# A change to a kernel

A Trainium2 kernel in Tile. Each change is traced through the code before it is run; then its result is given, and at the end why.

## The inputs

From the reference program:

~~~python
D_MODEL = 1024
BATCH = 1
SEQ = 1024
DEPTH = 1
GRID_W = 64
CTX_LEN = 256
HEAD_DIM = 64
N_Q_HEADS = 8
N_KV_HEADS = 2
GROUP = N_Q_HEADS // N_KV_HEADS
WINDOW = 128
BLOCK = 128
ROPE_THETA = 10000.0
N_FOURIER_GROUPS = 4
FOURIER_GROUP_CH = 128
FOURIER_W = N_FOURIER_GROUPS * FOURIER_GROUP_CH
Q_W = N_Q_HEADS * HEAD_DIM
KV_W = N_KV_HEADS * HEAD_DIM
IN_W = Q_W + 2 * KV_W + FOURIER_W + 2 * D_MODEL
D_FF = 2816
CONV_WIDTH = 3
EPS = 1e-6
NEG = -1e30
kernel_name = "hybrid_swa_fnet_convffn_dit_block"
_drawn_inputs = setup_inputs
def setup_inputs(seed: int = 0) -> dict:
    key = jax.random.key(seed)
    ks = jax.random.split(key, 19)
    f32 = jnp.float32
    D = D_MODEL
    def nrm(k, shape, s):
        return jax.random.normal(k, shape, f32) * s
    return {
        'x': nrm(ks[0], (BATCH, SEQ, D), 1.0),
        'c': nrm(ks[1], (BATCH, D), 1.0),
        'ctx': nrm(ks[2], (BATCH, CTX_LEN, D), 1.0),
        'c_ctx': nrm(ks[3], (D,), 1.0),
        'w_mod': nrm(ks[4], (DEPTH, D, 6 * D), 0.5 * D ** -0.5),
        'b_mod': nrm(ks[5], (DEPTH, 6 * D), 0.01),
        'g_pre1': 1.0 + nrm(ks[6], (DEPTH, D), 0.05),
        'g_post1': 1.0 + nrm(ks[7], (DEPTH, D), 0.05),
        'g_pre2': 1.0 + nrm(ks[8], (DEPTH, D), 0.05),
        'g_post2': 1.0 + nrm(ks[9], (DEPTH, D), 0.05),
        'w_in': nrm(ks[10], (DEPTH, D, IN_W), D ** -0.5),
        'sink': nrm(ks[11], (DEPTH, N_Q_HEADS), 0.5),
        'w_pa': nrm(ks[12], (DEPTH, Q_W, D), Q_W ** -0.5),
        'w_pf': nrm(ks[13], (DEPTH, FOURIER_W, D), FOURIER_W ** -0.5),
        'w_out': nrm(ks[14], (DEPTH, D, D), D ** -0.5),
        'w_up': nrm(ks[15], (DEPTH, D, 2 * D_FF), D ** -0.5),
        'conv_w': nrm(ks[16], (DEPTH, CONV_WIDTH, D_FF), CONV_WIDTH ** -0.5),
        'conv_b': nrm(ks[17], (DEPTH, D_FF), 0.01),
        'w_down': nrm(ks[18], (DEPTH, D_FF, D), D_FF ** -0.5),
    }
def setup_inputs(seed=0):
    import zlib
    import numpy as np
    out = dict(_drawn_inputs(seed))
    spreads = {}
    factors = {'b_mod': 3.678,
     'g_pre1': 3.364,
     'g_post1': 3.702,
     'g_pre2': 2.998,
     'g_post2': 3.798,
     'sink': 64.0,
     'conv_b': 28.297}
    for name, (base, spread) in spreads.items():
        noise = np.random.default_rng([zlib.crc32(name.encode()), seed]).standard_normal(out[name].shape)
        drawn = base * np.exp(spread * noise) if base else spread * noise
        out[name] = __import__('jax').numpy.asarray(drawn.astype(out[name].dtype))
    for name, factor in factors.items():
        out[name] = (out[name] * factor).astype(out[name].dtype)
    return out
~~~

## The kernel

This version passes the check below. Parts that the changes do not touch are left out, as marked.

~~~python
import math
from contextlib import ExitStack
import numpy as np
import concourse.bass as bass
import concourse.tile as tile
from concourse import mybir
from concourse._compat import with_exitstack
F = mybir.dt.float32
R = mybir.dt.float32r
AF = mybir.ActivationFunctionType
ALU = mybir.AluOpType
AX = mybir.AxisListType
P = 128
D = 1024
# ... lines 15 to 17 left out
KT = D // P
NH, NKV, HD, GRP = 8, 2, 64, 4
FF = 2816
# ... lines 21 to 30 left out
def block_kernel(ctx: ExitStack, tc: tile.TileContext, t: dict, out: bass.AP, dbg: dict):
    nc = tc.nc
    PSUM = bass.MemoryType.PSUM
    def pool(name, bufs=1, side=None, space=None):
# ... lines 35 to 39 left out
        return tc.alloc_tile_pool(name=name, bufs=bufs, reuse_waits="tile", **kw) if space != bass.MemoryType.DRAM else tc.alloc_tile_pool(name=name, bufs=bufs, space=space)
# ... lines 41 to 45 left out
    def s(name, dtype=F):
        return spool.tile([P, 512], dtype, tag="s", name=name, bufs=40)
    load = nc.sync.dma_start
    store = nc.sync.dma_start
    copy = nc.scalar.copy
    def tt(out, a, b, op, eng=None):
        return (eng or nc.vector).tensor_tensor(out=out, in0=a, in1=b, op=op)
    def add(out, a, b, eng=None):
        return tt(out, a, b, ALU.add, eng)
    def sub(out, a, b, eng=None):
        return tt(out, a, b, ALU.subtract, eng)
    def mul(out, a, b, eng=None):
        return tt(out, a, b, ALU.mult, eng)
    def split(hi, lo, src, lo_eng=None):
        copy(hi, src)
        sub(lo, src, fbits(hi), lo_eng)
    def mm3(ps, a, b, start, stop):
        (ah, al), (bh, bl) = a, b
        nc.tensor.matmul(ps, ah, bh, start=start, stop=False, skip_group_check=True)
        nc.tensor.matmul(ps, ah, bl, start=False, stop=False, skip_group_check=True)
        nc.tensor.matmul(ps, al, bh, start=False, stop=stop, skip_group_check=True)
    ident = const.tile([P, P], F, name="ident")
    load(out=ident, in_=t["ident"])
    ones = const.tile([P, P], F, name="ones")
    nc.vector.memset(ones, 1.0)
    vec = const.tile([P, VROWS], F, name="vec")
    sv = const.tile([P, 16], F, name="sv")
    ax = const.tile([P, 2, KT], F, name="ax")
    sx = const.tile([P, 2, KT], F, name="sx")
    a2 = const.tile([P, KT], F, name="a2")
    s2 = const.tile([P, KT], F, name="s2")
# ... lines 77 to 79 left out
    sga_d, sgf_d = dscr("sga_d", [D, S]), dscr("sgf_d", [D, S])
    mf_d = dscr("mf_d", [D, S])
    x1_d = dscr("x1_d", [S, D])
    gt_d = dscr("gt_d", [2, P, D])
    small = pool("small", 1, side="left")
    def tiny(name, n, bufs=4, dtype=F):
        return small.tile([P, n], dtype, tag=f"ty{n}", name=name, bufs=bufs)
    def rstd_of(parts, name, fill=None):
        v = tiny(f"v{name}", 1, 16)
        add(v, parts[:, 0:1], parts[:, 1:2])
        nc.vector.tensor_scalar(out=v, in0=v, scalar1=1.0 / D, scalar2=EPS, op0=ALU.mult, op1=ALU.add)
# ... lines 91 to 97 left out
        nc.vector.scalar_tensor_tensor(out=n1, in0=r, scalar=v, in1=r, op0=ALU.mult, op1=ALU.mult)
        nc.vector.tensor_scalar(out=n1, in0=n1, scalar1=-0.5, scalar2=1.5, op0=ALU.mult, op1=ALU.add)
        r2 = tiny(f"r2{name}", 1, 16)
        mul(r2, r, n1)
        return r2
    def rstd_steps(parts, name):
        v, sq, r, n1, r2 = (tiny(f"{n}{name}", 1, 16) for n in ("v", "sq", "r", "n1", "r2"))
        def one():
            add(v, parts[:, 0:1], parts[:, 1:2])
            nc.vector.tensor_scalar(out=v, in0=v, scalar1=1.0 / D, scalar2=EPS, op0=ALU.mult, op1=ALU.add)
            nc.scalar.activation(out=sq, in_=v, func=AF.Sqrt)
        def two():
            nc.vector.reciprocal(out=r, in_=sq)
            nc.vector.scalar_tensor_tensor(out=n1, in0=r, scalar=v, in1=r, op0=ALU.mult, op1=ALU.mult)
            nc.vector.tensor_scalar(out=n1, in0=n1, scalar1=-0.5, scalar2=1.5, op0=ALU.mult, op1=ALU.add)
            mul(r2, r, n1)
        return one, two, r2
    def transpose8(xn, psf, name):
        res = []
        for kh in range(2):
            pt = psf(f"pt{name}{kh}")
            for k in range(4):
                nc.tensor.transpose(pt[:, k * P:(k + 1) * P], xn[kh][:, k * P:(k + 1) * P], ident)
            res.append(pt)
        return res
    MOV = {"P1": "B11", "P2": "B21", "P3": "B22", "P4": "T4n", "P5": "T1", "P6": "T2", "P7": "T3"}
    OPS = ("B11", "B21", "T2", "T1", "T3", "T4n", "B22")
    def hb_tiles(hp, ops, n, ta="ha", tb="hb"):
        res = {}
        for o in ops:
            a = [hp.tile([P, 3, 512], R, tag=ta, name=f"{o}a{i}", bufs=n) for i in range(2)]
            b = [hp.tile([P, 1, 512], R, tag=tb, name=f"{o}b{i}", bufs=n) for i in range(2)]
            res[o] = list(zip(a, b))
        return res
    def hb_puts(hb, o, srcs, eng=None):
        for i, ks in ((0, slice(0, 3)), (1, slice(3, 4))):
            for c, src in srcs.items():
                split(*(x[i][:, :, c * P:(c + 1) * P] for x in hb[o]), src.rearrange("p (k n) -> p k n", k=4)[:, ks, :], eng)
    def hb_part(hb, o, cs, k0, k1, eng=None):
        for c, src in cs.items():
            for i, (a, b) in enumerate(((0, 3), (3, 4))):
                a, b = max(a, k0), min(b, k1)
                if a < b:
                    split(*(x[i][:, a - 3 * i:b - 3 * i, c * P:(c + 1) * P] for x in hb[o]),
                          src[:, a * P:b * P].rearrange("p (k n) -> p k n", n=P), eng)
    def moving(hb):
        return {o: [[a[:, 0, :], a[:, 1, :], a[:, 2, :], b[:, 0, :]] for a, b in hb[o]] for o in hb}
    START = [(j, p) for p in ("P1", "P2", "P5", "P6", "P7") for j in range(3)] + [(0, "P4"), (0, "P3")]
    STA = {"P1": "A11", "P2": "A12", "P3": "S4", "P4": "A22", "P5": "S1", "P6": "S2", "P7": "S3"}
    BANK = {"P1": "X", "P6": "X", "P7": "X", "P4": "X", "P5": "Y", "P3": "Y", "P2": "Z"}
    FIRST = {"P1", "P5", "P2"}
    def wino_items(n, start=()):
        items = list(start)
        for i in range(n + 1):
            for p in ("P1", "P2", "P4", "P3", "P6", "P5", "P7"):
                j = i - 1 if p in ("P4", "P3") else i
# ... lines 154 to 161 stand in the diff
            ld, _, nm, _, nk = pairs[j]
            parts = ld[p]
            w = nk * P
            if len(parts) == 1:
                st[j][STA[p]] = s(f"r{p}_{nm}")[:, :w]
                load(out=st[j][STA[p]], in_=parts[0])
                return
            if 2 * w <= 512:
                both = s(f"b{p}_{nm}", R)
                st[j][p] = both[:, :w], both[:, w:2 * w]
            else:
                st[j][p] = s(f"h{p}_{nm}", R)[:, :w], s(f"l{p}_{nm}", R)[:, :w]
            for x, src in zip(st[j][p], parts):
                load(out=fbits(x), in_=src)
        def do_load(j, keys=("A11", "A21", "A12", "A22")):
            ld, _, nm, _, nk = pairs[j]
            for k in keys:
                if k not in st[j]:
                    st[j][k] = s(f"{k}_{nm}")[:, :nk * P]
                    ld(k, st[j][k])
        def do_add(j, o):
            d, nm, w = st[j], pairs[j][2], pairs[j][4] * P
            if o in d:
# ... lines 185 to 200 stand in the diff
            nm, w = pairs[j][2], pairs[j][4] * P
            st[j][p] = (s(f"h{p}_{nm}", R)[:, :w], s(f"l{p}_{nm}", R)[:, :w])
            split(*st[j][p], st[j][STA[p]], eng)
            if not ready(j):
                rest(j)
        def rest(j):
            if "P1" in st[j] and "S3" in st[j]:
                do_add(j, "S2")
                if "P2" in st[j]:
                    do_add(j, "S4")
        def do_mm(j, p, ks=None):
            d, (_, _, nm, hb, nk) = st[j], pairs[j]
            b = BANK[p]
            if p in FIRST and not (ks and ks[0]):
                d[b] = psf(f"{b}_{nm}")
            hi, lo = d[p]
            bh, bl = hb[MOV[p]]
            for k in ks or range(nk):
                mm3(d[b], (hi[:, k * P:(k + 1) * P], lo[:, k * P:(k + 1) * P]), (bh[k], bl[k]),
                    p in FIRST and k == 0, k == nk - 1)
        def do_evac(j, p):
            d, ev, nm = st[j], pairs[j][1], pairs[j][2]
            if p in ("P1", "P6", "P7"):
                d["s" + p] = s(f"sn{p}_{nm}")
                copy(d["s" + p], d["X"])
            q = {"P2": (11, "Z", "sP1"), "P3": (12, "Y", "sP6"), "P4": (21, "X", None), "P7": (22, "Y", "sP7")}.get(p)
            return ev(q[0], d[q[1]], d.get(q[2])) if q else None
        def do_hi(j, p):
            if p in st[j] or ("half", p) in st[j]:
                return
            nm, w = pairs[j][2], pairs[j][4] * P
            st[j]["half", p] = (s(f"h{p}_{nm}", R)[:, :w], s(f"l{p}_{nm}", R)[:, :w])
            copy(st[j]["half", p][0], st[j][STA[p]])
        def do_lo(j, p):
            if p in st[j]:
                return
            st[j][p] = hi, lo = st[j].pop(("half", p))
            sub(lo, st[j][STA[p]], fbits(hi))
# ... lines 239 to 243 left out
        def flush(k):
            fns = due.pop(k, [])
            for fn in fns:
                for n, f in fn() or ():
                    if n:
                        at_item(k + n, f)
                    else:
                        fns.append(f)
        def ahead(k):
            for i in range(k + 1, min(k + 12, m)):
                j, p = items[i]
                if ready(j):
                    if i <= k + (9 if len(pairs[j][0][p]) == 1 else 6) and (j, p) not in seen["l"]:
# ... lines 257 to 261 left out
            for i in range(k + 1, min(k + 6, m)):
                j = items[i][0]
                if not ready(j) and j not in seen["a"]:
                    seen["a"].add(j)
                    do_add(j, "S1")
                    do_add(j, "S3")
                    rest(j)
            for n, fn in ((4, do_lo), (5, do_hi)):
                for i in range(k + 1, min(k + n, m)):
                    if fn is do_lo and ("half", items[i][1]) not in st[items[i][0]] and items[i][1] not in st[items[i][0]]:
                        do_hi(*items[i])
                    fn(*items[i])
        def run2(k0, k1):
            for k in range(k0, k1):
                for h in hooks.get(k, ()):
# ... lines 277 to 279 left out
                j, p = items[k]
                do_mm(j, p)
                d, ev, nm = st[j], pairs[j][1], pairs[j][2]
                if p in ("P1", "P6", "P7"):
                    d["s" + p] = s(f"sn{p}_{nm}")
                    copy(d["s" + p], d["X"])
                    if ready(j):
                        at_item(k + 1, lambda ev=ev, q={"P1": 11, "P6": 12, "P7": 22}[p], x=d["s" + p]: ev(q, None, x))
                q = {"P2": (11, "Z", "sP1"), "P3": (12, "Y", "sP6"), "P4": (21, "X", None), "P7": (22, "Y", "sP7")}.get(p)
# ... lines 289 to 292 left out
        m = len(items)
        def lead(k):
            for ahead, what in ((11, "l"), (5, "a"), (3, "c")):
                if 0 <= k + ahead < m:
                    j, p = items[k + ahead]
# ... lines 298 to 302 left out
                    elif j not in seen[what]:
# ... lines 304 to 306 left out
                        else:
                            do_add(j, "S1")
                            do_add(j, "S3")
                            rest(j)
        def main(k):
            do_mm(*items[k])
            with tc.high_priority(offset=300):
                post[k + 1] = do_evac(*items[k])
            after(k)
        def after(k):
            for fn in later.pop(k, ()):
                fn()
            if post.get(k):
                fn = post.pop(k)()
                if fn:
                    later.setdefault(k + 2, []).append(fn)
        def run(k0, k1):
            for k in range(k0, k1):
                for h in hooks.get(k, ()):
                    h()
                lead(k)
                if k >= 0:
                    main(k)
            if k1 == m:
                after(m)
        def mm(k, ks=None):
            do_mm(*items[k], ks)
        def evac(k, late=False):
            post[k + 1] = do_evac(*items[k])
            if not late:
                after(k)
        def evac2(k):
            do_evac(*items[k])
        if slots:
            return run2, ahead, flush, due, do_load, do_conv, do_add, mm, evac2, st
        return run, lead, main, do_load, do_conv, do_add, mm, evac, after, st
    psA = pool("psA", 1, space=PSUM)
    def ps(name):
        return psA.tile([P, 512], F, tag="ps", name=name, bufs=8)
    for r0 in range(0, VROWS, P):
        nr = min(P, VROWS - r0)
        vt = s(f"vt{r0}")
        load(out=vt[:nr, :P], in_=t["vecs"][r0:r0 + nr, :])
        pv = ps(f"pv{r0}")
        nc.tensor.transpose(pv[:, :nr], vt[:nr, :P], ident[:nr, :nr])
        copy(vec[:, r0:r0 + nr], pv[:, :nr])
    nc.scalar.activation(out=sv, in_=vec[:, VC:VC + 16], func=AF.Sigmoid)
    nc.scalar.activation(out=small.tile([P, 1], F, name="warm"), in_=sv[:, 0:1], func=AF.Sqrt, scale=0.0)
    mul(sv, sv, vec[:, VC:VC + 16])
    hbp = pool("hb1", 1, side="right")
    hb = hb_tiles(hbp, ("B11", "T1"), 4, "ga", "gb")
    misc = pool("miscW", 1, side="left")
    sv32 = misc.tile([P, KT, 32], F, name="sv32")
    nc.vector.memset(sv32, 0.0)
    nc.vector.tensor_copy(sv32[:, :, 0:2], sv.rearrange("p (c k) -> p k c", c=2))
    sel = misc.tile([P, 2], F, name="sel")
    nc.vector.tensor_reduce(out=sel, in_=ident.rearrange("p (g c) -> p c g", g=4)[:, 0:2, :], op=ALU.add, axis=AX.X)
    x_in = t["x"]
    w_mod = t["w_mod"]
    hraw = {}
    def wm_load(k, c0):
        wm = misc.tile([P, 512], F, tag="wm", name=f"wm{c0}_{k}", bufs=6)
        load(out=wm, in_=w_mod[k * P:(k + 1) * P, c0:c0 + 512])
        return wm
    xs, wms = {}, {}
    junk = misc.tile([P, 512], F, tag="junk", name="junk")
    def x_load(tk):
        xs[tk] = [s(f"x{tk}{i}") for i in range(2)]
        for i in range(2):
            load(out=xs[tk][i], in_=x_in[tk * P:(tk + 1) * P, i * 512:(i + 1) * 512])
    def wm_quarter(a, q, k):
        load(out=a.rearrange("p (w c) -> p w c", w=2),
             in_=w_mod[k * P:(k + 1) * P, :2 * D].rearrange("p (w c) -> p w c", w=2)[:, :, q * 256:(q + 1) * 256])
    def wm_stage(q):
        for k in range(KT):
            i = q % 2 * 8 + k
            if i == 15:
                a = misc.tile([P, 512], F, tag="wm", name=f"wm{q}", bufs=6)
            else:
                if i % 3 == 0:
                    st_.append(hbp.tile([P, 3, 512], F, tag="ha", name=f"ws{q}{i}", bufs=10))
                a = st_[-1][:, i % 3, :]
            wms[q, k] = a
            wm_quarter(a, q, k)
    st_ = []
    def x_square(tk):
        if tk % 2 == 0:
            xss[tk] = tiny(f"ss{tk}", 4, 16)
        ss = xss[tk - tk % 2]
        for i in range(2):
            nc.scalar.activation(out=junk, in_=xs[tk][i], func=AF.Square, accum_out=ss[:, tk % 2 * 2 + i:tk % 2 * 2 + i + 1])
    xss, xr_ = {}, {}
    def x_norm(tk, fill=()):
# ... lines 400 to 406 left out
        nc.vector.tensor_scalar(out=v, in0=v, scalar1=1.0 / D, scalar2=EPS, op0=ALU.mult, op1=ALU.add)
# ... lines 408 to 410 left out
        mul(n1, r, r)
        mul(n1, n1, v)
        between()
        nc.vector.tensor_scalar(out=n1, in0=n1, scalar1=-0.5, scalar2=1.5, op0=ALU.mult, op1=ALU.add)
        mul(r, r, n1)
        for t_ in range(2):
            xr_[tk + t_] = r[:, t_:t_ + 1]
        for f in fill:
            f()
    def x_scale(tk, h, eng):
        if eng is None:
            nc.scalar.activation(out=xs[tk][h], in_=xs[tk][h], func=AF.Identity, scale=xr_[tk])
        else:
            eng.tensor_scalar(out=xs[tk][h], in0=xs[tk][h], scalar1=xr_[tk], scalar2=1.0, op0=ALU.mult, op1=ALU.mult)
    def affine(out, src, kh, eng, ks):
        for k in ks:
            a, b = ax[:, 0, kh * 4 + k:kh * 4 + k + 1], sx[:, 0, kh * 4 + k:kh * 4 + k + 1]
            o, i = out[:, k * P:(k + 1) * P], src[:, k * P:(k + 1) * P]
            if eng is None:
                nc.scalar.activation(out=o, in_=i, func=AF.Identity, scale=a, bias=b)
            else:
                eng.tensor_scalar(out=o, in0=i, scalar1=a, scalar2=b, op0=ALU.mult, op1=ALU.add)
    def x_turn(tk):
        pt[tk] = transpose8(xs[tk], ps, f"x{tk}")
    pt = {}
# ... lines 436 to 448 stand in the diff
        for k in ks:
            g = k % 4 * 32
            nc.tensor.matmul(modp[q][g:g + 32, :], sv32[:, k, :], wms[q, k], start=k < 4, stop=k >= 4, skip_group_check=True)
    def mod_copy(q):
        rows = s(f"mc{q}")
        nc.vector.tensor_copy(rows, modp[q])
        modp[q] = rows
    def mod_turn(q):
        pm = ps(f"pm{q}")
        for i in range(4):
            nc.tensor.matmul(pm[:, 2 * i:2 * i + 2], modp[q][:, i * P:(i + 1) * P], sel, start=True, stop=True)
        modp[q] = pm
    def mod_vec(q):
        k0, ks = 2 * q, slice(2 * q, 2 * q + 2)
        for c in range(2):
            add(sx[:, c, ks], modp[q][:, c:4:2], vec[:, VSH1 + k0:VSH1 + k0 + 2])
            add(ax[:, c, ks], modp[q][:, 4 + c:8:2], vec[:, VSC1 + k0:VSC1 + k0 + 2])
            nc.vector.scalar_tensor_tensor(out=ax[:, c, ks], in0=ax[:, c, ks], scalar=1.0, in1=vec[:, VG1 + k0:VG1 + k0 + 2],
                                           op0=ALU.add, op1=ALU.mult)
    w_in = t["w_in"]
    ropet = [[misc.tile([P, 512], F, tag=f"rope{i}{h}", name=f"rope{i}{h}") for h in range(2)] for i in range(2)]
    def rope_load():
        for i in range(2):
            for h in range(2):
                load(out=ropet[i][h], in_=t["rope"][i, :, h * 512:(h + 1) * 512])
    SWAP = [(i + 16) % 32 for i in range(32)]
    def w_quads(w, c1, c2):
        def ld(key, q):
            c, kh = (c1, c2)[int(key[1]) - 1], int(key[2]) - 1
            load(out=q.rearrange("p (k c) -> p k c", k=4),
                 in_=w[kh * 512:(kh + 1) * 512, c:c + P].rearrange("(k p) c -> p k c", p=P))
        return ld
    def raw_evac(post, name):
        def ev(q, pst, sn):
            d = s(f"c{q}_{name}")
            if sn is None:
                copy(d, pst)
# ... lines 486 to 489 left out
    def rope_split(src, h, name, dst, r):
        sh = s(f"sh{name}")
        nc.vector.stream_shuffle(sh, src, SWAP)
        mul(sh, sh, ropet[1][h], nc.gpsimd)
        mul(src, src, ropet[0][h])
        add(src, src, sh, nc.gpsimd)
        def done():
            hi, lo = s(f"rh{name}", R), s(f"rl{name}", R)
            split(hi, lo, src)
            for d, part in zip(dst, (hi, lo)):
                store(out=d[r:r + P, h * 512:(h + 1) * 512], in_=fbits(part))
        return done
# ... lines 502 to 512 left out
            store(out=(sga_d, sgf_d)[m][j * P:(j + 1) * P, h * 512:(h + 1) * 512], in_=d)
        return post
    ft = {}
    def post_f(j):
        def post(m, h, d):
            ft[j + m, h] = d
        return post
    mov = moving(hb)
    def w_in_pair(c1, c2, post, nm):
        return (w_quads(w_in, c1, c2), raw_evac(post, nm), nm, mov, 4)
    def g_pair(j):
        return w_in_pair(GA0 + j * P, GF0 + j * P, post_g(j), f"g{j}")
    pairs = []
    for j in range(6):
        pairs.append(g_pair(j))
        if j == 2:
            pairs.append(w_in_pair(K0, V0, post_kv, "kv"))
        if j in (2, 4):
            pairs.append(w_in_pair(Q0 + (j - 2) * P, Q0 + (j - 1) * P, post_q(j - 2), f"q{j - 2}"))
    pairs += [w_in_pair(F0 + j * P, F0 + (j + 1) * P, post_f(j), f"f{j}") for j in (0, 2)]
    pairs += [g_pair(j) for j in (6, 7)]
    items = wino_items(len(pairs), START)
    hooks = {}
# ... lines 536 to 556 stand in the diff
            else:
                add(a2[:, ks], pc[:, :4], vec[:, VSC2 + h * 4:VSC2 + h * 4 + 4])
# ... lines 559 to 586 stand in the diff
        ss = tiny(f"css{i}", 2, 8)
        for h in range(2):
            load(out=xt[h], in_=t["ctx"][i * P:(i + 1) * P, h * 512:(h + 1) * 512])
            junk = s(f"jc{i}{h}")
            nc.scalar.activation(out=junk, in_=xt[h], func=AF.Square, accum_out=ss[:, h:h + 1])
        r = rstd_of(ss, f"c{i}")
        for h in range(2):
            nc.vector.tensor_scalar_mul(xt[h], xt[h], r)
        cxt[i] = xt
    def ctx_turn(i):
        for kh, pt in enumerate(transpose8(cxt[i], ps, f"c{i}")):
            for k in range(4):
                kk = kh * 4 + k
                if i == 0 and k % 2 == 0:
                    hcr[kk // 2] = s(f"hcr{kk // 2}")
                o = (kk % 2) * L + i * P
                o, a, b = hcr[kk // 2][:, o:o + P], ax[:, 1, kk:kk + 1], sx[:, 1, kk:kk + 1]
                if kh == 0:
                    nc.scalar.activation(out=o, in_=pt[:, k * P:(k + 1) * P], func=AF.Identity, scale=a, bias=b)
                else:
                    nc.vector.tensor_scalar(out=o, in0=pt[:, k * P:(k + 1) * P], scalar1=a, scalar2=b, op0=ALU.mult, op1=ALU.add)
    def ctx_split():
# ... lines 609 to 615 left out
    def fold_group(g):
# ... lines 617 to 622 left out
        sub(tu[:, g:g + 1], pt_[:, o:o + 1], pt_[:, o + 1:o + 2])
        sub(tu2[:, g:g + 1], pt_[:, o + 2:o + 3], pt_[:, o + 3:o + 4])
# ... lines 625 to 627 left out
        sub(fo[:, 1:], f0[:, 1:], f1[:, :0:-1], nc.gpsimd)
# ... lines 629 to 631 left out
        for w, src in enumerate((fe, fo)):
            d = s(f"fd{g}{w}")
            for e, op in enumerate((add, sub) if w == 0 else (sub, add)):
# ... lines 635 to 639 left out
            fold[g].append(d)
    NI = len(items)
    where = {it: k for k, it in enumerate(items)}
    NP = len(pairs)
    for g in range(4):
        at(where[NP - 4 + g // 2, "P3"] + 2 + g % 2, lambda g=g: fold_group(g))
    at(NI - 14, lambda: ctx_norm(0))
    at(NI - 13, lambda: ctx_norm(1))
    at(NI - 10, lambda: ctx_turn(0))
    at(NI - 8, lambda: ctx_turn(1))
    at(NI - 6, ctx_split)
    vT, dtr = [], {}
    def late_loads(i):
        if i == 0:
            c128.append(s("c128"))
            load(out=c128[0][:, :2 * P], in_=t["dftc"])
            alt.append(s("alt"))
            load(out=alt[0], in_=t["alt"].to_broadcast([P, 512]))
        elif i == 1:
            for j in range(4):
                wkv[j] = s(f"wkv{j}")
                load(out=wkv[j].rearrange("p (k c) -> p k c", k=2),
                     in_=w_in[j * 256:(j + 1) * 256, K0:K0 + 256].rearrange("(k p) c -> p k c", p=P))
        elif i == 2:
            for j in range(4):
                wr = wkv[j]
                wkv[j] = (s(f"wkvh{j}", R), s(f"wkvl{j}", R))
                split(*wkv[j], wr)
        elif i == 3:
            for h in range(2):
                vT.append(s(f"vT{h}"))
                load(out=vT[h], in_=v_d[:, h * 512:(h + 1) * 512])
        else:
            for j in range(2):
                dtr[0, j] = s(f"dt0{j}")
                load(out=dtr[0, j], in_=t["dft"][0, j * P:(j + 1) * P, :])
# ... lines 676 to 682 stand in the diff
        wm_stage(0)
        wm_stage(1)
        for j in range(3):
            pre(j, ("A11",))
        wm_stage(2)
        wm_stage(3)
        x_load(4)
        x_load(5)
        pre(0, ("A12",))
        x_load(6)
        x_load(7)
        pre(1, ("A12",))
        pre(2, ("A12",))
        for j in range(3):
            pre(j, ("A21", "A22"))
        rope_load()
        hb.update(hb_tiles(hbp, [o for o in OPS if o not in hb], 10))
        mov.update(moving(hb))
        for tk in range(2):
            x_square(tk)
        x_norm(0)
        for tk in range(2, 4):
            x_square(tk)
        for tk in range(2):
            for i in range(2):
                x_scale(tk, i, nc.vector)
        x_turn(0)
        x_turn(1)
        x_norm(2)
        mod_rows(0, range(4))
        for tk in range(2, 4):
            for i in range(2):
                x_scale(tk, i, nc.vector)
        x_raw(0)
        x_raw(1)
        x_turn(2)
        x_turn(3)
        x_raw(2)
        x_raw(3)
        mod_rows(0, range(4, 8))
# ... lines 723 to 755 stand in the diff
                nc.tensor.transpose(p_[:, k * P:(k + 1) * P], xs[tk][kh][:, k * P:(k + 1) * P], ident)
# ... lines 757 to 854 stand in the diff
            lead(k)
            evac(k)
        for k in range(15, 17):
            lead(k)
            mm(k)
            evac(k)
    run(17, NI - 5)
    with tc.manual_schedule():
        lead(NI - 5)
        lead(NI - 4)
        mm(NI - 5)
        evac(NI - 5)
        for i in range(3, 5):
            late_loads(i)
        late_loads(2)
        mm(NI - 4)
        mm(NI - 3)
        evac(NI - 3)
        pkv = [ps(f"pkv{m}") for m in range(2)]
        for j in range(4):
            wh, wl = wkv[j]
            for k in range(2):
# ... lines 877 to 881 left out
        ptu = ps("ptu")
# ... lines 883 to 886 left out
        misc.release()
        hbp.release()
        mid = pool("mid", 1, side="right")
        miscA = pool("miscA", 1, side="left")
        def m2(name, dtype=F):
            return mid.tile([P, 512], dtype, tag="m", name=name, bufs=28)
        def mp(name, w, dtype=F):
            return mid.tile([P, 640], dtype, tag="p", name=name, bufs=12)[:, :w]
        def m4(name, dtype=F):
            return mid.tile([P, 1024], dtype, tag="l", name=name, bufs=6)
# ... lines 897 to 906 left out
        for kv in range(NKV):
            kt_ = m4(f"kst{kv}", R)
            load(out=fbits(kt_[0:64, :]), in_=kh_d[kv * 64:(kv + 1) * 64, :])
            load(out=fbits(kt_[64:128, :]), in_=kl_d[kv * 64:(kv + 1) * 64, :])
            kst.append(kt_)
        mask = miscA.tile([P, 1152], F, tag="mask", name="mask")
        load(out=mask, in_=t["mask"])
        snk = miscA.tile([P, NH], F, tag="snk", name="snk")
        load(out=snk, in_=t["sink"].to_broadcast([P, NH]))
# ... lines 916 to 919 left out
        copy(vcT[:, :L], pkv[1][:, :L])
# ... lines 921 to 923 left out
        for kv in range(NKV):
            load(out=fbits(kc[0:64, kv * L:(kv + 1) * L]), in_=fbits(kcs[kv * 64:(kv + 1) * 64, :L]))
            load(out=fbits(kc[64:128, kv * L:(kv + 1) * L]), in_=fbits(kcs[kv * 64:(kv + 1) * 64, L:]))
        for j in range(2):
            dtr[1, j] = s(f"dt1{j}")
            load(out=dtr[1, j], in_=t["dft"][1, j * P:(j + 1) * P, :])
        nsnk = miscA.tile([P, NH], F, tag="nsnk", name="nsnk")
        nc.vector.tensor_scalar_mul(nsnk, snk, -1.0)
        after(NI - 2)
        evac(NI - 2)
        after(NI - 1)
        evac(NI - 1)
        after(NI)
        psA.release()
    psB = pool("psB", 1, space=PSUM)
    def ps1(name, tag="ps", bufs=2):
        return psB.tile([P, 512], F, tag=tag, name=name, bufs=bufs)
    vst = {}
    def v_stack(i, src):
        pv = ps1(f"pvs{i}", "pt")
# ... lines 944 to 948 left out
        copy(hi[:, :, 0, :], pvv)
        sub(hi[:, :, 1, :], pvv, fbits(hi[:, :, 0, :]))
# ... lines 951 to 953 left out
    def dft_chan(g):
        chan[g] = []
        for w in range(2):
            pa_ = ps1(f"pab{g}{w}", "pt")
# ... lines 958 to 961 left out
            chan[g].append((hi, lo))
    pqs = {}
    def dft_pos(g, wide=False):
        if wide:
            pp = psB.tile([P, 1024], F, tag="ss", name=f"ppq{g}", bufs=2)
# ... lines 967 to 974 left out
    def dft_out(g):
# ... lines 976 to 978 left out
        for w, e in ((0, 0), (1, 1)):
            cs = slice(e * 256, e * 256 + 256)
            m = 4 + 4 * w + g
            nc.vector.scalar_tensor_tensor(out=tmp[:, cs], in0=alt[:, :256], scalar=tuo[:, m:m + 1], in1=pq[w][:, cs], op0=ALU.mult, op1=ALU.add)
        sub(o0[:, 0::2], tmp[:, :256], pq[1][:, :256])
        sub(o0[:, 1::2], pq[0][:, 256:], tmp[:, 256:])
# ... lines 985 to 1001 left out
    class Unit:
# ... lines 1003 to 1040 left out
        def turn(self, j):
            pp = ps1(f"pp{self.nm}{j}", "pt")
            for g in range(GRP):
                nc.tensor.transpose(pp[:, g * P:(g + 1) * P], self.pt[g][:, j * P:(j + 1) * P], ident)
            self.parts[j] = (m2(f"ph{self.nm}{j}", R), m2(f"pl{self.nm}{j}", R))
            split(*self.parts[j], pp)
# ... lines 1047 to 1054 left out
        def fold(self):
# ... lines 1056 to 1058 left out
            c0 = (self.b % 4) * P
# ... lines 1060 to 1065 left out
        load(out=raw.rearrange("p (k c) -> p k c", k=4), in_=w[:, j * P:(j + 1) * P].rearrange("(k p) c -> p k c", p=P))
        return raw
    def merge_w(w, j, nm, eng=nc.gpsimd, raw=None):
# ... lines 1069 to 1226 left out
    def ps(name):
        return psC.tile([P, 512], F, tag="ps", name=name, bufs=8)
# ... lines 1229 to 1239 left out
        load(out=raw, in_=t["w_out"][k * P:(k + 1) * P, h * 512:(h + 1) * 512])
        if h == 0:
            if k == 0:
                w0 = [hbl.tile([P, 3, 512], R, tag="ha", name=f"w0a{i}", bufs=4)[:, j, :] for i in range(4) for j in range(3)]
                w0s.extend(w0 + [hbl.tile([P, 1, 512], R, tag="hb", name=f"w0b{i}", bufs=4)[:, 0, :] for i in range(4)])
# ... lines 1245 to 1256 left out
    yp, ry, pt = {}, {}, {}
    for h in range(2):
        load(out=G1[h], in_=gt_d[0, :, h * 512:(h + 1) * 512])
    def y_mm(tk, h, ks=range(KT)):
# ... lines 1261 to 1274 left out
    def y_norm(tk, n, fill=()):
# ... lines 1276 to 1303 left out
        eng.tensor_scalar(out=zn[tk, h], in0=xr[tk][h], scalar1=ry[tk, 1], scalar2=1.0, op0=ALU.mult, op1=ALU.mult)
    def y_turn(tk):
        pt[tk] = transpose8([zn[tk, h] for h in range(2)], ps, f"z{tk}")
        for kh in range(2):
            h2[tk, kh] = s(f"h2{tk}{kh}")
    def y_affine(tk, kks, eng):
        for kk in kks:
            kh, c = kk // 4, slice(kk % 4 * P, kk % 4 * P + P)
# ... lines 1312 to 1316 left out
    for tk in range(NT):
# ... lines 1318 to 1325 left out
    CH = [(0, HF % 3)] + [(c, 3) for c in range(HF % 3, HF, 3)]
# ... lines 1327 to 1348 left out
    def up_pair(i, f):
        gt = {}
        def finish():
# ... lines 1352 to 1356 left out
            def conv():
                nc.vector.scalar_tensor_tensor(out=tb, in0=u[:, 0:1024], scalar=cw[0], in1=tb, op0=ALU.mult, op1=ALU.add)
                nc.vector.scalar_tensor_tensor(out=tb, in0=u[:, 2:1026], scalar=cw[2], in1=tb, op0=ALU.mult, op1=ALU.add)
# ... lines 1360 to 1387 left out
    def d_load(c, kh, n):
        k0, nk = CH[c]
# ... lines 1390 to 1396 left out
    def d_place(c, o):
        slot = (c * 7 + OPS.index(o)) % 9
        parts = []
        for i in range(2):
            if slot < 7:
                hp, n = (hbl, 4) if slot < 2 else (hbp, 10)
                a = hp.tile([P, 3, 512], R, tag="ha", name=f"d{o}{c}{i}", bufs=n)
                parts.append([a[:, k, :] for k in range(3)])
            else:
                hp, n = (hbl, 4) if slot == 7 and i == 0 else (hbp, 10)
                parts.append([hp.tile([P, 1, 512], R, tag="hb", name=f"d{o}{c}{i}{k}", bufs=n)[:, 0, :] for k in range(3)])
# ... lines 1408 to 1419 left out
        def diff(d, a, b, k, eng=None):
# ... lines 1421 to 1463 left out
    def down_pair(c, m):
        last = c == len(CH) - 1
        ld = {p: [d[m] for d in g_d[c, p]] for p in STA}
        half = set()
# ... lines 1468 to 1501 left out
    hb = hb_tiles(hbl, ("B11", "B21"), 4)
    mov = moving(hb)
    START = [(j, p) for p, n in (("P1", 3), ("P2", 2), ("P5", 3), ("P6", 3), ("P7", 3)) for j in range(n)] + [(0, "P4"), (0, "P3"), (1, "P4")]
    pairs = [(w_quads(t["w_up"], f * P, FF + f * P), up_pair(i, f), f"u{f}", mov, 4)
# ... lines 1506 to 1510 left out
    items = wino_items(len(pairs), START)
    pos = {it: k for k, it in enumerate(items)}
    hooks = {}
# ... lines 1514 to 1524 left out
    run, ahead, flush, due, pre, conv, sums, mm, evac, st = wino(pairs, items, ps, hooks, True)
    with tc.manual_schedule():
        for tk in range(NT):
# ... lines 1528 to 1565 left out
        hbp = pool("hb2", 1, side="right")
        hb.update(hb_tiles(hbp, OPS[2:], 10))
        mov.update(moving(hb))
        def t1(c, eng=None):
            sub(h2[c, 0], h2[c + 4, 0], h2[c, 0], eng)
        def t2(c, eng=None):
# ... lines 1572 to 1688 left out
def _tables():
    f32 = np.float32
    half = HD // 2
# ... lines 1692 to 1695 left out
    ar, ac = (row[:, None] * inv).astype(f32), (col[:, None] * inv).astype(f32)
# ... lines 1697 to 1709 left out
    pc = 2 * np.pi * ((c[:, None] * c[None, :]) % P) / P
# ... lines 1711 to 1722 left out
def _arrays(a):
# ... lines 1724 to 1728 left out
    rows = np.stack([b[2], a["g_post1"].reshape(D), b[5], a["g_post2"].reshape(D)])
# ... lines 1730 to 1748 left out
~~~

## The check

Each version is built for the chip and then run in the instruction-level simulator with its race detector on. The run must end, and the outputs must be finite and agree with the reference within bounds. A version can fail by a data race, a semaphore race, a deadlock, NaN or inf, wrong values, a read of memory that it has not written, or a refusal by the build. The simulator fills memory that was never written with NaN and refuses most reads of bytes that still belong to an earlier tile. Tile gives a tile its slot at its first write; tiles of one tag take their slots in the order in which the code first writes them, while other ready work may be reordered; a deadlock over slots is found when the kernel is built. The race detector takes semaphore waits and drains, with what follows from them, as order. Queue order serves between TensorE's matmuls and transposes, except in the row-tile case below; on another engine it does not order a compute instruction's write after an earlier compute instruction's read, whatever the distance. It also counts as data races, when nothing orders them, two engines on one PSUM bank and 32-partition quadrant, reads included; two matmuls from different row tiles of one tiling mode into one bank and quadrant; and two Pool instructions in which different Q7 cores both read or both write the same 16 partitions, the cores being counted from each operand's start partition. A wait on an engine's compute instruction covers its earlier compute instructions. Most reads of SBUF or PSUM bytes last written under another tensor's name are refused, padding included.

## Change 1, to the kernel above

~~~diff
--- before.py
+++ after.py
@@ -154,8 +154,9 @@
                 if 0 <= j < n and (j, p) not in items:
                     items.append((j, p))
         return items
-    def wino(pairs, items, psf, hooks, slots=False):
+    def wino(pairs, items, psf, hooks, slots=False, seng=None):
         st = [dict() for _ in pairs]
+        seng = seng or nc.gpsimd
         def ready(j):
             return isinstance(pairs[j][0], dict)
         def do_fetch(j, p):
@@ -185,16 +186,16 @@
                 return
             if o == "S1":
                 d[o] = s(f"{o}_{nm}")[:, :w]
-                add(d[o], d["A21"], d["A22"], nc.gpsimd)
+                add(d[o], d["A21"], d["A22"], seng)
             elif o == "S3":
                 d[o] = d["A21"]
-                sub(d[o], d["A11"], d["A21"], nc.gpsimd)
+                sub(d[o], d["A11"], d["A21"], seng)
             elif o == "S2":
                 d[o] = d["A11"]
-                sub(d[o], d["S1"], d["A11"], nc.gpsimd)
+                sub(d[o], d["S1"], d["A11"], seng)
             else:
                 d[o] = d["A12"]
-                sub(d[o], d["A12"], d["S2"], nc.gpsimd)
+                sub(d[o], d["A12"], d["S2"], seng)
         def do_conv(j, p, eng=None):
             if p in st[j]:
                 return
@@ -436,13 +437,15 @@
     def x_raw(tk):
         hraw[tk, 1] = s(f"hr{tk}1")
         copy(hraw[tk, 1], pt[tk][1])
-    def x_first(tk, ks=range(4), kh=0):
+    def x_first(tk, ks=range(4), kh=0, eng=None):
         if ks[0] == 0:
             hraw[tk, kh] = s(f"hr{tk}{kh}")
-        affine(hraw[tk, kh], pt[tk][kh], kh, nc.vector if (tk + kh) % 2 else None, ks)
+        affine(hraw[tk, kh], pt[tk][kh], kh, eng, ks)
     def x_second(tk, ks, eng):
         affine(hraw[tk, 1], hraw[tk, 1], 1, eng, ks)
     modp = {}
+    sel0 = misc.tile([P, P], F, name="sel0")
+    nc.vector.tensor_scalar_mul(sel0, ones, sel[:, 0:1])
     def mod_rows(q, ks):
         if ks[0] == 0:
             modp[q] = ps(f"mr{q}")
@@ -536,21 +539,21 @@
     def at(k, *fns):
         hooks.setdefault(k, []).extend(fns)
     def gate_rows(i, h):
-        def done(acc):
+        def done(rows):
             pg = ps(f"pg{i}{h}")
-            nc.tensor.matmul(pg, ones, acc, start=True, stop=True)
+            nc.tensor.matmul(pg, sel0, rows, start=True, stop=True)
             bt, gp = s(f"bt{i}{h}"), s(f"gp{i}{h}")
             load(out=bt, in_=t["rows"][2 * i:2 * i + 1, h * 512:(h + 1) * 512].to_broadcast([P, 512]))
             load(out=gp, in_=t["rows"][2 * i + 1:2 * i + 2, h * 512:(h + 1) * 512].to_broadcast([P, 512]))
             add(bt, pg, bt)
-            mul(bt, bt, gp, nc.gpsimd)
+            mul(bt, bt, gp)
             store(out=gt_d[i, :, h * 512:(h + 1) * 512], in_=bt)
         return done
     def col_vec(w, h):
-        def done(acc):
+        def done(rows):
             pc = ps(f"pc{w}{h}")
             for k in range(4):
-                nc.tensor.matmul(pc[:, k:k + 1], acc[:, k * P:(k + 1) * P], ones[:, 0:1], start=True, stop=True)
+                nc.tensor.matmul(pc[:, k:k + 1], rows[:, k * P:(k + 1) * P], sel[:, 0:1], start=True, stop=True)
             ks = slice(h * 4, h * 4 + 4)
             if w == 0:
                 add(s2[:, ks], pc[:, :4], vec[:, VSH2 + h * 4:VSH2 + h * 4 + 4])
@@ -559,28 +562,38 @@
                 nc.vector.scalar_tensor_tensor(out=a2[:, ks], in0=a2[:, ks], scalar=1.0, in1=vec[:, VG2 + h * 4:VG2 + h * 4 + 4],
                                                op0=ALU.add, op1=ALU.mult)
         return done
-    groups = []
-    for h in range(2):
-        for c0, done in ((2 * D, gate_rows(0, h)), (3 * D, col_vec(0, h)), (4 * D, col_vec(1, h)), (5 * D, gate_rows(1, h))):
-            groups.append((c0 + h * 512, done))
-    wmt, accs = {}, {}
-    def adaln_load(i):
-        g, k = divmod(i, KT)
-        wmt[i] = wm_load(k, groups[g][0])
-    def adaln_step(i):
-        g, k = divmod(i, KT)
-        if k == 0:
-            accs[g] = s(f"acc{g}")
-            nc.vector.tensor_scalar_mul(accs[g], wmt[i], sv[:, k:k + 1])
-        else:
-            nc.vector.scalar_tensor_tensor(out=accs[g], in0=wmt[i], scalar=sv[:, k:k + 1], in1=accs[g], op0=ALU.mult, op1=ALU.add)
-    def a0(i):
-        return 17 + i * 7 // 8
-    for i in range(8 * KT):
-        at(a0(i), lambda i=i: adaln_load(i))
-        at(a0(i) + 4, lambda i=i: adaln_step(i))
-        if i % KT == KT - 1:
-            at(a0(i) + 7, lambda g=i // KT: groups[g][1](accs[g]))
+    groups = [((c0 * 2 + h) * 512, done) for c0, f in ((2, lambda h: gate_rows(0, h)), (3, lambda h: col_vec(0, h)),
+                                                       (4, lambda h: col_vec(1, h)), (5, lambda h: gate_rows(1, h)))
+              for h, done in ((h, f(h)) for h in range(2))]
+    wmt, rowp = {}, {}
+    def ada_load(g, ks, spare=True):
+        for k in ks:
+            if k < 6 and spare:
+                if k % 3 == 0:
+                    st_.append(hbp.tile([P, 3, 512], F, tag="ha", name=f"wa{g}{k}", bufs=10))
+                wmt[g, k] = st_[-1][:, k % 3, :]
+                load(out=wmt[g, k], in_=w_mod[k * P:(k + 1) * P, groups[g][0]:groups[g][0] + 512])
+            else:
+                wmt[g, k] = wm_load(k, groups[g][0])
+    def ada_rows(g, half):
+        if half == 0:
+            rowp[g] = ps(f"ar{g}")
+        for k in range(half * 4, half * 4 + 4):
+            o = k % 4 * 32
+            nc.tensor.matmul(rowp[g][o:o + 32, :], sv32[:, k, :], wmt[g, k], start=k < 4, stop=k >= 4, skip_group_check=True)
+    def ada_copy(g):
+        rows = s(f"ac{g}")
+        copy(rows, rowp[g])
+        rowp[g] = rows
+    def ada_done(g):
+        groups[g][1](rowp[g])
+    for g in (6, 7):
+        k0 = 20 + (g - 6) * 10
+        for k in range(KT):
+            at(k0 + k, lambda g=g, k=k: ada_load(g, (k,), False))
+        at(k0 + 8, lambda g=g: ada_rows(g, 0))
+        at(k0 + 12, lambda g=g: (ada_rows(g, 1), ada_copy(g)))
+        at(k0 + 15, lambda g=g: ada_done(g))
     hcr, hc, cxt, wkv = {}, {}, {}, {}
     def ctx_norm(i):
         xt = [s(f"cx{i}{h}") for h in range(2)]
@@ -676,7 +689,7 @@
     c128, alt = [], []
     for i, k in enumerate((14, 11)):
         at(NI - k, lambda i=i: late_loads(i))
-    run, lead, main, pre, conv, sums, mm, evac, after, st = wino(pairs, items, ps, hooks)
+    run, lead, main, pre, conv, sums, mm, evac, after, st = wino(pairs, items, ps, hooks, seng=nc.vector)
     with tc.manual_schedule():
         for tk in range(4):
             x_load(tk)
@@ -723,33 +736,47 @@
         mod_copy(0)
         mod_turn(0)
         mod_vec(0)
-        for c in (0, 1, 2, 3):
-            x_first(c, (0, 1))
+        def alt_(i):
+            return nc.vector if i % 2 else None
+        for c in range(4):
+            x_first(c, (0, 1), 0, alt_(c))
         hb_part(hb, "B11", {c: hraw[c, 0] for c in (0, 2, 1, 3)}, 0, 2)
         mod_rows(1, range(8))
+        ada_load(0, range(KT))
+        conv(0, "P1")
+        mm(0, range(2))
         mod_copy(1)
+        conv(1, "P1")
         mod_turn(1)
         mod_vec(1)
         for tk in range(4):
-            x_first(tk, (2, 3))
-        conv(0, "P1")
-        mm(0, range(2))
-        conv(1, "P1")
+            x_first(tk, (2, 3), 0, alt_(tk))
+        mm(1, range(2))
+        conv(2, "P1")
         hb_part(hb, "B11", {c: hraw[c, 0] for c in (0, 2, 1, 3)}, 2, 4)
-        conv(2, "P1")
-        mm(1, range(2))
         mm(2, range(2))
+        mod_rows(2, range(8))
+        ada_load(1, range(KT))
         mm(0, range(2, 4))
-        mod_rows(2, range(8))
         mod_copy(2)
+        mod_turn(2)
         mm(1, range(2, 4))
-        mod_turn(2)
         mod_vec(2)
+        engs = (nc.vector, None, None, nc.vector)
+        b21 = {c: hraw[c, 1] for c in (0, 1, 3, 2)}
+        for c in range(4):
+            x_second(c, (0, 1), engs[c])
         mod_rows(3, range(4))
         mm(2, range(2, 4))
         mod_rows(3, range(4, 8))
+        ada_load(2, range(KT))
+        hb_part(hb, "B21", b21, 0, 2)
+        conv(0, "P2")
         mod_copy(3)
         mod_turn(3)
+        x_square(4)
+        x_square(5)
+        mod_vec(3)
         def turn(tk, kh):
             p_ = ps(f"ptx{tk}{kh}")
             for k in range(4):
@@ -757,98 +784,112 @@
             pt.setdefault(tk, {})[kh] = p_
         def t1(c, eng=None):
             sub(hraw[c, 0], hraw[c + 4, 0], hraw[c, 0], eng)
-        engs = (nc.vector, None, nc.gpsimd, nc.vector)
-        b21 = {c: hraw[c, 1] for c in (0, 3, 1, 2)}
-        for c in range(4):
-            x_second(c, (0, 1), engs[c])
-        mod_vec(3)
-        hb_part(hb, "B21", b21, 0, 2, nc.gpsimd)
         for c in range(4):
             x_second(c, (2, 3), engs[c])
-        x_square(4)
-        x_square(5)
-        conv(0, "P2")
+        hb_part(hb, "B21", b21, 2, 4)
+        mm(3)
         x_norm(4)
         for tk in (4, 5):
             x_scale(tk, 0, nc.vector)
-        mm(3, range(2))
+        conv(1, "P2")
+        x_square(6)
+        x_square(7)
         for tk in (4, 5):
             turn(tk, 0)
-        x_square(6)
-        conv(1, "P2")
-        x_square(7)
+        conv(2, "P2")
+        mm(4)
         x_norm(6)
         for tk in (6, 7):
             x_scale(tk, 0, nc.vector)
-        hb_part(hb, "B21", b21, 2, 4)
         for tk in (4, 5):
-            x_scale(tk, 1, nc.gpsimd)
-        conv(2, "P2")
-        mm(4, range(2))
-        for tk in (4, 5):
-            x_first(tk, range(4))
-        mm(3, range(2, 4))
+            x_first(tk, range(4), 0, alt_(tk))
+        ada_rows(0, 0)
         for tk in (6, 7):
             turn(tk, 0)
-        mm(4, range(2, 4))
-        t1(0, nc.gpsimd)
-        t1(1, nc.gpsimd)
+        for tk in (6, 7):
+            x_first(tk, range(4), 0, alt_(tk))
+        mm(5)
+        ada_rows(0, 1)
+        for c in range(4):
+            t1(c)
         sums(0, "S1")
-        for tk in (6, 7):
-            x_first(tk, range(4))
-        mm(5)
+        hb_puts(hb, "T1", {c: hraw[c, 0] for c in range(4)})
+        conv(0, "P5")
+        ada_copy(0)
+        ada_load(3, range(KT))
+        for tk in range(4, 8):
+            x_scale(tk, 1, None)
+        ada_rows(1, 0)
+        ada_rows(1, 1)
+        ada_copy(1)
+        ada_load(4, range(KT))
         for tk in (4, 5):
             turn(tk, 1)
-        for tk in (6, 7):
-            x_scale(tk, 1, nc.gpsimd)
-        hb_puts(hb, "T1", {c: hraw[c, 0] for c in range(2)})
-        t1(2)
-        t1(3)
-        conv(0, "P5")
-        hb_puts(hb, "T1", {c: hraw[c, 0] for c in range(2, 4)})
-        for j in range(1, 3):
-            sums(j, "S1")
         for j in range(3):
             evac(j)
         for j in range(3, 6):
             evac(j, True)
+        sums(1, "S1")
+        conv(1, "P5")
         for tk in (4, 5):
             x_first(tk, range(4), 1)
-        conv(1, "P5")
+        ada_done(0)
         mm(6)
         for tk in (6, 7):
             turn(tk, 1)
+        sums(2, "S1")
         conv(2, "P5")
-        for j in range(7, 9):
-            mm(j)
         for tk in (6, 7):
             x_first(tk, range(4), 1)
+        mm(7)
+        ada_rows(2, 0)
         for j in range(3):
             sums(j, "S3")
             sums(j, "S2")
+        conv(0, "P6")
+        mm(8)
+        ada_rows(2, 1)
+        ada_done(1)
         for c in range(4):
             sub(hraw[c, 0], hraw[c + 4, 1], hraw[c, 0])
-        for j in range(3):
-            conv(j, "P6")
         hb_puts(hb, "T2", {c: hraw[c, 0] for c in range(4)})
-        for j in range(9, 12):
-            mm(j)
-        for c in range(4):
-            sub(hraw[c + 4, 0], hraw[c + 4, 1], hraw[c + 4, 0], nc.gpsimd)
+        ada_copy(2)
+        ada_load(5, range(KT))
+        ada_rows(3, 0)
+        ada_rows(3, 1)
+        ada_done(2)
+        ada_copy(3)
+        conv(1, "P6")
+        conv(2, "P6")
+        mm(9)
+        ada_rows(4, 0)
+        ada_done(3)
         for j in range(4, 7):
             after(j)
         evac(9)
+        for c in range(4):
+            sub(hraw[c + 4, 0], hraw[c + 4, 1], hraw[c + 4, 0])
+        mm(10)
+        ada_rows(4, 1)
+        ada_copy(4)
         hb_puts(hb, "T3", {c: hraw[c + 4, 0] for c in range(4)})
+        mm(11)
+        ada_rows(5, 0)
+        ada_done(4)
         for j in range(3):
             conv(j, "P7")
         evac(10)
         evac(11)
         for c in range(4):
-            sub(hraw[c, 0], hraw[c, 1], hraw[c, 0], nc.gpsimd)
+            sub(hraw[c, 0], hraw[c, 1], hraw[c, 0])
         for k in range(-12, 12):
             lead(k)
-        for j in range(12, 15):
-            mm(j)
+        mm(12)
+        ada_rows(5, 1)
+        ada_copy(5)
+        mm(13)
+        mm(14)
+        ada_done(5)
         hb_puts(hb, "T4n", {c: hraw[c, 0] for c in range(4)})
         hb_puts(hb, "B22", {c: hraw[c + 4, 1] for c in range(4)})
         for k in range(12, 15):
~~~

### Trace

**Step 1. The hunks in order.**
- `wino` gains `seng=None`; the S1..S4 sums run on `seng or nc.gpsimd`.
- `x_first` takes an engine. New tile `sel0` `[P, P]` F in `misc` (512 B per partition).
- `gate_rows` and `col_vec` take `rows` and contract with `sel0` or `sel[:, 0:1]`; one `mul` moves to Vector.
- The accumulate chain on Vector is replaced by `ada_load`/`ada_rows`/`ada_copy`/`ada_done`: tags "ha" (10), "wm" (6), "ps" (8), "s" (40). Groups 6 and 7 go on hooks 20..45.
- The first `wino` call passes `seng=nc.vector`.
- The manual block is reordered, with groups 0..5 threaded through it.

**Step 2. Does the new contraction give the old numbers?**
`sel` sums `ident` over g for c = 0, 1, so `sel[p, 0]` is 1 at p = 0, 32, 64, 96. `sv32[:, k, 0]` is `sv[:, k]`, the value the old chain multiplied by. `ada_rows` places k at partitions `k % 4 * 32`: row 0 gets k=0 and 4, row 32 gets 1 and 5, and so on. `start=k < 4` opens each quadrant once, and `stop=k >= 4` closes it. The Trainium skill's PSUM page says that `first_mm` clears bits per bank and written quadrant, so the four column groups do not disturb each other. All use K=128, hence one row tile.
`sel0[p, m] = sel[p, 0]`, so `pg[m, n]` is the sum of the four rows on every partition; `pc[:, k]` gets the same sum transposed. Each output column in `pc` is one matmul, so repeated `start=True` clears only bits, not data. The 32-wide weights write all 128 partitions (zeros in columns 2..31), so `copy(rows, rowp[g])` reads nothing unwritten.

**Step 3. Group indices.**
The comprehension gives (2,h0), (2,h1), (3,h0), (3,h1), (4,h0), (4,h1), (5,h0), (5,h1). `(c0*2+h)*512` equals c0·1024 + h·512, as before. `f(h)` is evaluated while `f` is current. For `a2`, `done` for groups 4 and 5 writes both halves; groups 2 and 3 write `s2`; 0, 1, 6, 7 write all of `gt_d`. Nothing is left unwritten.

**Step 4. Tag "ha", 10 slots, manual order.**
The weight stages write W0..W4 (q 0 and 1) and W5..W9 (q 2 and 3): 10 live. `mod_rows(1)` ends W0..W4; `ada_load(0)` adds two: 7. `mod_rows(2)` ends W5, W6; `ada_load(1)`: 7. `mod_rows(3)` ends W7..W9; `ada_load(2)`: 6. B21: 8. `ada_rows(0, 1)`: 6, `ada_load(3)`: 8. `ada_rows(1, 1)`: 6, `ada_load(4)`: 8. `ada_rows(2, 1)`: 6; T2: 8; `ada_load(5)`: exactly 10 (groups 3, 4, 5, B21, T2). Rows 3 and rows 4: 6. T3: 8. `ada_rows(5, 1)`: 6. T4n and B22: 10. Every new tile finds a slot whose last reader stands earlier in the code.

**Step 5. Tag "wm", 6 slots.**
Each `ada_load` of 0..5 takes two (k = 6, 7). With `wm3` live, loads 0 and 1 make 5; `mod_rows(3)` frees it and load 2 makes 6. Loads 3, 4, 5 each follow the rows of groups 0, 1, 2: 6 each time.
Groups 6 and 7 put eight loads (hooks 20..27) before `ada_rows(6, 0)` at 28. Is that a deadlock? `run(17, NI - 5)` stands outside `manual_schedule`. The seventh load waits for a slot, while the matmul on k=0 needs only load 0 and a "ps" slot, neither of which depends on the seventh load. It is other ready work and goes ahead, then frees the slot. With 13 pairs NI = 91, so hooks 20..45 all run. This costs time at most.

**Step 6. Tag "ps", 8 banks, manual order.**
After `x_raw(3)`: four half-0 turns and `mr0`, 5; after `mod_vec(0)`: 4. `mr1` 5, X0 6, copy 5, `pm1` 6, then 5. The second `x_first` leaves X0. X1, X2: 3. `mr2`, `pm2`, `mr3`, `pm3` each peak at 4. Z0 4, two turns 6, Z1 7, `x_first(4), (5)` 5, `ar0` 6, two turns 8, `x_first(6), (7)` 6, Z2 7, `ada_copy(0)` 6. `ar1` 7 then 6; turns (4,1), (5,1) 8; evacs of P2 release Z: 5; `x_first` 3. `pg` 4 then 3. Y0 4, two turns 6, then 4; Y1 5, `ar2` 6, Y2 7, `pg` 8 then 7, copy 6. `ar3` 7, `pc` 8, then 6. `ar4` 7, `pc` 8, 7, copy 6. `ar5` 7, `pc` 8, 7, copy 6, the last `pc` 7. Never nine.

**Step 7. Tag "s", 40 slots, at the tightest point.**
Just before `ada_done(0)`: A tiles 12, S1 for pairs 0 and 1: 2, P5 halves of pairs 0 and 1: 4, `hraw` 14 (c,0 and c,1 for 0..3; 40..70; 41, 51), `xs` of 6 and 7 second half: 2, `ac0` and `ac1`: 2, three evacuated P2 results: 3. Total 39. `matmul(pg, sel0, rows)` is the last reader of `ac0` and precedes the first writes of `bt` and `gp`: 38 + 2 = 40. It fits with none spare. The evacuation's `sn` branch is left out, as are the post bodies; the printed `d = s(...)` is counted. Later: `mm(6)`, turns, S1, P5 and `x_first` return to 39, then `mm(7)` and the S2 sums fall to 34; the three P6 conversions reach at most 38.

**Step 8. Value order in the reordered block.**
`x_second(c, (0, 1))` needs `ax` columns 4, 5, written by `mod_vec(2)` above it. `(2, 3)` needs 6, 7, from `mod_vec(3)` above it. Both `hb_part` calls of B21 precede `mm(3)`, which now runs all four k. `t1` follows both B11 puts and all `x_first(4..7)`. T2 follows `x_first(6, 7, 1)`; T3 reads `hraw[c + 4, 0]` after T1 used it; T4n follows T2's puts. `sums(j, "S3")` precedes "S2", which overwrites A11 after every P1 conversion. `x_scale(tk, 1, None)` follows `x_norm(4)` and `x_norm(6)` and precedes the kh=1 turns. `mm(6..8)` follow their P5 conversions.

**Step 9. Legality and space.**
Vector takes one PSUM input in `add(bt, pg, bt)`; the sums that move to Vector have SBUF operands from partition 0. Matmul outputs at 0/32/64/96 are legal column tiles, 512 fp32 in one bank. GpSimd gains no PSUM operand.
Space in bytes: "s" 81920; hb1 32768 + 81920 = 114688; misc 1024 + 32 + 12288 + 2048 + 8192 + 512 = 24096. Sum 220704 of 229376 active. Const and small tiles are about 4 KB from the printed shapes, though VROWS is left out; growth is 512 B. The builder's exact limit is not shown.

**Step 10. Weighing.**
No fault was found. The tags fill to their exact counts (10, 6, 8, 40) without overrun, which reads as fitted. The riskiest new access is the first write of `gp` in `ada_done(0)` with all other "s" slots live; it is closed by `nc.tensor.matmul(pg, sel0, rows, ...)` standing before it as `ac0`'s last reader. The residual risk is a slot taken in an omitted line, or space. The forecast is a pass.

Verdict before the run: it passes the check (chance of passing: 83 in 100).

### Result

The version passed the check. It also gave the right result on a Trainium2 chip.

## Why change 1 passed

A near version deadlocked:

~~~text
DeadlockException: Deadlock detected!
Tile ptx51_799 (needed by I-800, InstMatmult from kernel.py::783) is waiting for a slot of tag 'ps' of pool 'psA' (bufs=8); all of that tag's slots are held by X_g0_415, X_g1_447, X_g2_474, Z_g0_616, Z_g1_666, Z_g2_708, ar1_789, ptx41_794.
If the tiles on a line above must be live at the same time, raise bufs= for their tag or give some of them another tag.
  line 1781, in kernel: with tile.TileContext(nc, schedule_with_timeline_sim=True) as tc:
~~~

From that version to this one:

~~~diff
--- before.py
+++ after.py
@@ -802,11 +802,13 @@
         for tk in (6, 7):
             x_scale(tk, 0, nc.vector)
+        for tk in (4, 5):
+            x_first(tk, range(4), 0, alt_(tk))
         ada_rows(0, 0)
         for tk in (6, 7):
             turn(tk, 0)
+        for tk in (6, 7):
+            x_first(tk, range(4), 0, alt_(tk))
         mm(5)
         ada_rows(0, 1)
-        for tk in range(4, 8):
-            x_first(tk, range(4), 0, alt_(tk // 2 + 1))
         for c in range(4):
             t1(c)
@@ -819,21 +821,24 @@
             x_scale(tk, 1, None)
         ada_rows(1, 0)
+        ada_rows(1, 1)
+        ada_copy(1)
+        ada_load(4, range(KT))
         for tk in (4, 5):
             turn(tk, 1)
-        ada_rows(1, 1)
-        ada_done(0)
-        for tk in (6, 7):
-            turn(tk, 1)
-        mm(6)
-        for j in range(1, 3):
-            sums(j, "S1")
-            conv(j, "P5")
-        ada_copy(1)
-        ada_load(4, range(KT))
         for j in range(3):
             evac(j)
         for j in range(3, 6):
             evac(j, True)
-        for tk in range(4, 8):
+        sums(1, "S1")
+        conv(1, "P5")
+        for tk in (4, 5):
+            x_first(tk, range(4), 1)
+        ada_done(0)
+        mm(6)
+        for tk in (6, 7):
+            turn(tk, 1)
+        sums(2, "S1")
+        conv(2, "P5")
+        for tk in (6, 7):
             x_first(tk, range(4), 1)
         mm(7)
~~~

The deciding place is tag `ps`: eight banks in `psA`. After `ada_copy(0)` six are live: X for pairs 0 to 2, kept until P4, and Z for pairs 0 to 2. `ada_rows(1, 0)` makes seven. Here `ada_rows(1, 1)` and `ada_copy(1)` stand before `turn(tk, 1)` for tk 4 and 5, so `ar1` is released and the two turns make eight. Then `evac(j, True)` reads the three Z banks, leaving five, and `x_first(tk, range(4), 1)` for tk 4 and 5 reads the two turns, leaving three before the next new bank, `pg`.

In the near version the two turns stood between `ada_rows(1, 0)` and `ada_rows(1, 1)`. The message names its eight holders: three X, three Z, `ar1`, `ptx41`; `ptx51` is the ninth. `ar1` ends only at `ada_copy(1)`, which needs `ada_rows(1, 1)`, TensorE work placed behind the blocked turn. The evacuations that free Z came later still: they are given `sP1`, which a Scalar `copy` written after `ada_copy(1)` makes, so they likely waited behind it too. The cycle is closed. Moving only the rows or only the evacuations was not run.

The deciding rule comes from the message: a tile needs a free slot of its tag, and all eight were held. The near version gave no program, so nothing of it reached a chip.

The trace in hindsight. The forecast was right. Step 6 decided it: "`ar1` 7 then 6; turns (4,1), (5,1) 8; evacs of P2 release Z: 5" recounts exactly and is where the near version got stuck. The recounts of `ha` (at most 10), `wm` (6) and `s` (39, then 40) also agree. Step 10 ranked the `s` slots riskiest, while the near failure was over `ps`.

Step 7 rested on the left-out `sn` branch and post bodies. Step 9 measured 220704 bytes against 229376 active, though the SBUF page of the Trainium skill gives about 208 KiB usable; the pass settles that the build accepted the pools. It also settles step 5's doubt about eight loads on six `wm` slots outside `manual_schedule`.

To carry over. When new accumulators are threaded into a manually ordered block whose PSUM tag is nearly full, count live tiles at each first write, and check that the work which frees a slot is not queued behind the instruction waiting for one.
